# A change to a kernel

A Trainium2 kernel in Tile. Each change is traced through the code before it is run; then its result is given, and at the end why.

## The inputs

From the reference program:

~~~python
D_MODEL = 1024
BATCH = 1
SEQ = 1024
DEPTH = 1
DEC_BATCH = 1
DEC_SEQ = 1024
PAST_LEN = 128
F_WIDTH = D_MODEL
F_GROUPS = 4
F_GROUP_DIM = F_WIDTH // F_GROUPS
H_WIDTH = D_MODEL
H_ORDER = 2
N_DIR = 2
SHORT_CONV = 3
FILT_EMB = 33
FILT_BANDS = (FILT_EMB - 1) // 2
FILT_HIDDEN = 64
N_BRANCH = 2
RMS_EPS = 1e-6
DECAY_TARGET = 1e-2
FAST_DECAY_PCT = 0.3
SLOW_DECAY_PCT = 1.5
PROJ_COLS = 2 * F_WIDTH + (H_ORDER + 1) * H_WIDTH + H_WIDTH + N_BRANCH * D_MODEL
kernel_name = "fourier_hyena_gated_encoder"
_drawn_inputs = setup_inputs
def setup_inputs(seed: int = 0) -> dict:
    key = jax.random.key(seed)
    ks = jax.random.split(key, 20)
    f32 = jnp.float32
    nrm = lambda k, shape, s: jax.random.normal(k, shape, f32) * s
    base_decay = jnp.abs(jnp.linspace(math.log(DECAY_TARGET) / FAST_DECAY_PCT,
                                      math.log(DECAY_TARGET) / SLOW_DECAY_PCT,
                                      H_WIDTH, dtype=f32))
    decay = jnp.broadcast_to(base_decay, (DEPTH, N_DIR, H_ORDER, H_WIDTH))
    decay = decay + nrm(ks[11], (DEPTH, N_DIR, H_ORDER, H_WIDTH), 0.1)
    return {
        "x_prompt": nrm(ks[0], (BATCH, SEQ, D_MODEL), 1.0),
        "x_sample": nrm(ks[1], (DEC_BATCH, DEC_SEQ, D_MODEL), 1.0),
        "g_pre": 1.0 + nrm(ks[2], (DEPTH, D_MODEL), 0.02),
        "w_in": nrm(ks[3], (DEPTH, D_MODEL, PROJ_COLS), D_MODEL ** -0.5),
        "w_short": nrm(ks[4], (DEPTH, SHORT_CONV, 3 * H_WIDTH), SHORT_CONV ** -0.5),
        "filt_w1": nrm(ks[5], (DEPTH, FILT_EMB, FILT_HIDDEN), FILT_EMB ** -0.5),
        "filt_b1": nrm(ks[6], (DEPTH, FILT_HIDDEN), 0.1),
        "filt_freq1": 1.0 + nrm(ks[7], (DEPTH, FILT_HIDDEN), 0.05),
        "filt_w2": nrm(ks[8], (DEPTH, FILT_HIDDEN, FILT_HIDDEN), FILT_HIDDEN ** -0.5),
        "filt_b2": nrm(ks[9], (DEPTH, FILT_HIDDEN), 0.1),
        "filt_freq2": 1.0 + nrm(ks[10], (DEPTH, FILT_HIDDEN), 0.05),
        "filt_w3": nrm(ks[12], (DEPTH, FILT_HIDDEN, N_DIR * H_ORDER * H_WIDTH),
                       FILT_HIDDEN ** -0.5),
        "filt_decay": decay,
        "hyena_d": nrm(ks[13], (DEPTH, H_ORDER, H_WIDTH), 0.1),
        "w_fourier_out": nrm(ks[14], (DEPTH, F_WIDTH, D_MODEL), F_WIDTH ** -0.5),
        "w_hyena_out": nrm(ks[15], (DEPTH, H_WIDTH, D_MODEL), H_WIDTH ** -0.5),
        "b_merge": nrm(ks[16], (DEPTH, N_BRANCH * D_MODEL), 0.01),
        "w_out": nrm(ks[17], (DEPTH, D_MODEL, D_MODEL), D_MODEL ** -0.5),
        "g_post": 1.0 + nrm(ks[18], (DEPTH, D_MODEL), 0.02),
    }
def setup_inputs(seed=0):
    import zlib
    import numpy as np
    out = dict(_drawn_inputs(seed))
    spreads = {}
    factors = {'w_short': 4.295,
     'filt_w1': 6.69,
     'filt_b1': 8.0,
     'filt_freq1': 8.0,
     'filt_w2': 6.327,
     'filt_b2': 8.0,
     'filt_freq2': 8.0,
     'filt_w3': 6.168,
     'filt_decay': 8.0,
     'hyena_d': 3.872,
     'w_hyena_out': 4.272,
     'b_merge': 8.0,
     'g_post': 12.266,
     'w_fourier_out': 3.627}
    for name, (base, spread) in spreads.items():
        noise = np.random.default_rng([zlib.crc32(name.encode()), seed]).standard_normal(out[name].shape)
        drawn = base * np.exp(spread * noise) if base else spread * noise
        out[name] = __import__('jax').numpy.asarray(drawn.astype(out[name].dtype))
    for name, factor in factors.items():
        out[name] = (out[name] * factor).astype(out[name].dtype)
    return out
~~~

## The kernel

This version passes the check below. Parts that the changes do not touch are left out, as marked.

~~~python
import math
from contextlib import ExitStack
import numpy as np
import concourse.bass as bass
import concourse.tile as tile
from concourse import mybir
F32 = mybir.dt.float32
F32R = mybir.dt.float32r
I32 = mybir.dt.int32
AF = mybir.ActivationFunctionType
ALU = mybir.AluOpType
MUL, ADD, SUB = ALU.mult, ALU.add, ALU.subtract
P = 128
D = 1024
L = 1024
NB = 2
C8 = math.sqrt(0.5)
RMS_EPS = 1e-6
BANDS = 16
def _round12(x):
    u = np.ascontiguousarray(x, np.float32).view(np.uint32).astype(np.uint64)
    lsb = (u >> 12) & 1
    u = (u + 0x7FF + lsb) & 0xFFFFF000
    return u.astype(np.uint32).view(np.float32)
def _hl(x):
    h = _round12(x)
    l = _round12(x - h.astype(np.float64))
    return np.ascontiguousarray(np.stack([h, l], axis=1))
PAIRS = [(0, 0), (4, 0), (1, 0), (1, 1), (2, 0), (2, 1), (3, 0), (3, 1)]
def _tables():
# ... lines 31 to 64 left out
    tp = np.arange(258)
# ... lines 66 to 71 left out
    ae = np.zeros((2, 2, 258))
    ae[0, 0] = ae[1, 1] = 1.0 - 2.0 * (tp % 2)
    t["c_alt"] = ae.astype(np.float32).reshape(2, 2 * 258)
    c = np.arange(P)
# ... lines 76 to 87 left out
    f32 = np.float32
    pos = np.arange(L, dtype=f32)
    tn = pos / f32(L - 1)
    bands = np.linspace(1e-4, BANDS - 1, BANDS, dtype=f32)
    ang = (f32(2.0 * math.pi) * pos / f32(L))[:, None] * bands[None]
    z = np.concatenate([tn[:, None], np.cos(ang), -np.sin(ang)], axis=-1).astype(f32)
    order = []
    for m in range(4):
        order.append(256 * m + 128 + np.arange(P))
        order.append(256 * m + 127 - np.arange(P))
    order = np.concatenate(order)
    t["c_z"] = np.ascontiguousarray(z[order].T)
    v = np.zeros((P, 14), f32)
    v[:, 0:8] = -tn[order].reshape(8, P).T
# ... lines 102 to 108 left out
    t["c_vec"] = v
    t["c_id"] = np.eye(P, dtype=f32)
    return t
NH = 6
NF = 8
IOFF = {}
_o = 0
for _pi, (_f1, _hf) in enumerate(PAIRS):
    IOFF[_pi] = _o
    _o += 256 if _f1 == 0 else (512 if _f1 == 4 else 384)
INVW = _o
GROUPS = [(0, (0, 1)), (2, (4, 5)), (1, (2, 3)), (3, (6, 7))]
KOFF = {0: 0, 1: 6, 2: 10, 3: 14}
class Rooms:
    FIRST = ("q", "w3", "t1", "dec", "db", "x", "yl", "yh")
    def __init__(self, first, rest):
        self.first, self.rest = first, rest
    def tile(self, shape, dtype, tag, name, bufs):
        return (self.first if tag in self.FIRST else self.rest).tile(shape, dtype, tag=tag, name=name, bufs=bufs)
class K:
    def __init__(self, tc, a, dbg=None):
        self.tc, self.nc, self.a = tc, tc.nc, a
        self.dbg = dbg or {}
    def split(self, h, l, src, eng="pool", heng="act"):
        nc = self.nc
        if heng == "act":
            nc.scalar.copy(h, src)
        else:
            nc.vector.tensor_copy(h, src)
        self.sub(eng, l, src, h)
    def stt(self, eng, out, a, s, b, op0=MUL, op1=ADD):
        self.nc.vector.scalar_tensor_tensor(out, a, s, b, op0=op0, op1=op1)
    def tt(self, eng, out, a, b, op):
        e = self.nc.gpsimd if eng == "pool" else self.nc.vector
        e.tensor_tensor(out, a, b, op=op)
    def add(self, eng, out, a, b):
        self.tt(eng, out, a, b, ADD)
    def sub(self, eng, out, a, b):
        self.tt(eng, out, a, b, SUB)
    def mul(self, eng, out, a, b):
        self.tt(eng, out, a, b, MUL)
    def mm(self, out, lhsT, rhs, start, stop):
        self.nc.tensor.matmul(out, lhsT, rhs, start=start, stop=stop)
    def setup(self, ctx):
        tc, nc, a = self.tc, self.nc, self.a
        self.cp = cp = ctx.enter_context(tc.tile_pool(name="cp", bufs=1))
        self.ps = ctx.enter_context(tc.tile_pool(name="ps", bufs=2, space=bass.MemoryType.PSUM))
        self.dr = ctx.enter_context(tc.tile_pool(name="dr", bufs=1, space=bass.MemoryType.DRAM))
        def ld(name, shape, src, eng=nc.sync):
            t = cp.tile(shape, F32, name=name)
            eng.dma_start(t, src)
            return t
        self.ident = ld("ident", [P, P], a["c_id"])
        self.gpre = ld("gpre", [P, 8], a["g_pre"])
        self.vec = cp.tile([P, 14], F32, name="vec")
        self.th = cp.tile([P, 48], F32, name="th")
        self.wsh = cp.tile([P, 72], F32, name="wsh")
        self.bm = cp.tile([P, 16], F32, name="bm")
        self.invn = cp.tile([P, 16], F32, name="invn")
        self.ones = cp.tile([P, 2], F32, name="ones")
        nc.gpsimd.memset(self.ones, 1.0)
        dr = self.dr
        def dt(name, shape, dtype=F32):
            return dr.tile(shape, dtype, name=name)
        self.d_h = dt("d_h", [P, L])
        self.d_x = [[dt(f"d_x{b}_{k}", [P, L]) for k in range(8)] for b in range(NB)]
        self.d_fz = [[dt(f"d_fz{b}_{k}", [P, L]) for k in range(8)] for b in range(NB)]
# ... lines 176 to 178 left out
    def psum(self, tag, bufs, name):
        return self.ps.tile([P, 512], F32, tag=tag, name=name, bufs=bufs)
    def rstd(self, pool, out, ss, n):
        nc = self.nc
        m = pool.tile([P, n], F32, tag="rs_m", name="rs_m")
        t = pool.tile([P, n], F32, tag="rs_t", name="rs_t")
        nc.vector.tensor_scalar(m, ss, 1.0 / D, RMS_EPS, op0=MUL, op1=ADD)
        nc.vector.tensor_scalar(out.bitcast(I32), m.bitcast(I32), -0.5, float(0x5F3759DF), op0=MUL, op1=ADD)
        if n == 1:
            nc.vector.tensor_scalar(m, m, -0.5, None, op0=MUL)
            for _ in range(3):
                nc.vector.scalar_tensor_tensor(t, out, m, out, op0=MUL, op1=MUL)
                nc.vector.scalar_tensor_tensor(out, t, 1.5, out, op0=ADD, op1=MUL)
            return
        for _ in range(3):
            nc.vector.tensor_tensor(t, out, out, op=MUL)
            nc.vector.tensor_tensor(t, t, m, op=MUL)
            nc.vector.tensor_scalar(t, t, -0.5, 1.5, op0=MUL, op1=ADD)
            nc.vector.tensor_tensor(out, out, t, op=MUL)
    def sin_of(self, pool, out, src_ps, f, b, n):
        nc = self.nc
        y = pool.tile([P, 512], F32, tag=f"pp{n}", name="sy", bufs=1)
        k = pool.tile([P, 512], F32, tag=f"qp{n}", name="sk", bufs=1)
        nc.vector.tensor_scalar(y, src_ps, b, f, op0=ADD, op1=MUL)
        magic = 12582912.0
        nc.vector.tensor_scalar(k, y, 1.0 / (2 * math.pi), magic, op0=MUL, op1=ADD)
        nc.vector.tensor_scalar(k, k, -magic, None, op0=ADD)
        c1 = 6.28125
        r = 2 * math.pi - c1
        c2 = float(_round12(np.array([r]))[0])
        c3 = r - c2
        for c in (c1, c2, c3):
            self.stt("dve", y, k, -c, y)
        pi = 3.1415925
        nc.vector.tensor_scalar(y, y, pi, -pi, op0=ALU.min, op1=ALU.max)
        nc.scalar.activation(out, y, AF.Sin)
    def hidden(self, px, pf):
        nc, a, cp = self.nc, self.a, self.cp
        def t(shape, tag, dtype=F32):
            return pf.tile(shape, dtype, tag=tag, name=f"hd_{tag}", bufs=1)
        def tx(shape, name):
            return px.tile(shape, F32, tag="eo", name=name, bufs=2)
        z = px.tile([33, L], F32, tag="x", name="hd_z", bufs=3)
        nc.sync.dma_start(z, a["c_z"])
        w1 = t([33, P], "x50")
        w2 = t([64, P], "x51")
        fb = t([P, 4], "ex0")
        nc.sync.dma_start(w1, a["filt_w1"])
        nc.sync.dma_start(w2, a["filt_w2"])
        nc.sync.dma_start(fb, a["filt_fb"])
        h1, h2 = tx([P, L], "hd_1"), tx([P, L], "hd_2")
        for n in range(2):
            sl = slice(512 * n, 512 * n + 512)
            p = self.psum("mm", 4, f"ph1_{n}")
            nc.tensor.matmul(p, w1, z[:, sl], start=True, stop=True)
            self.sin_of(pf, h1[:, sl], p, fb[:, 0:1], fb[:, 1:2], n)
        for n in range(2):
            sl = slice(512 * n, 512 * n + 512)
            p = self.psum("mm", 4, f"ph2_{n}")
            nc.tensor.matmul(p, w2, h1[0:64, sl], start=True, stop=True)
            self.sin_of(pf, h2[:, sl], p, fb[:, 2:3], fb[:, 3:4], n)
        nc.sync.dma_start(self.d_h, h2)
    def xstage(self, b, px, pf, fo):
        nc, a = self.nc, self.a
        ss = px.tile([P, 8], F32, tag="ss", name=f"ss{b}")
        rs = px.tile([P, 8], F32, tag="rs", name=f"rs{b}")
        xs = []
        for m in range(8):
            if b == 0 and m < 6:
                x = pf.tile([P, D], F32, tag=("fA", "fB", "ee0", "ee1", "oo0", "oo1")[m], name=f"x0_{m}", bufs=1)
            else:
                x = px.tile([P, D], F32, tag="x", name=f"x{b}_{m}", bufs=3)
            (nc.sync if m % 2 else nc.scalar).dma_start(x, a[f"x{b}"][m * P:(m + 1) * P, :])
            sq = px.tile([P, D], F32, tag="xg", name="sq", bufs=2)
            nc.scalar.activation(sq, x, AF.Square, accum_out=ss[:, m:m + 1])
            xs.append(x)
        self.rstd(px, rs, ss, 8)
        if b == 0:
            for m in range(8):
                if m % 2:
                    nc.scalar.activation(xs[m], xs[m], AF.Copy, scale=rs[:, m:m + 1])
                else:
                    nc.vector.tensor_scalar(xs[m], xs[m], rs[:, m:m + 1], None, op0=MUL)
        xv = a[f"x{b}"].rearrange("(m p) c -> p m c", p=P)
        for k in range(8):
            if b == 0:
                xk = lambda m: xs[m][:, k * P:(k + 1) * P]
            else:
                xt = px.tile([P, 8, P], F32, tag="x", name=f"xk{b}_{k}", bufs=3)
                nc.sync.dma_start(xt, xv[:, :, k * P:(k + 1) * P])
                nc.vector.tensor_tensor(xt, xt, rs.unsqueeze(2).to_broadcast([P, 8, P]), op=MUL)
                xk = lambda m: xt[:, m]
            xg = px.tile([P, L + 2], F32, tag="xg", name=f"xg{b}_{k}", bufs=2)
            nc.gpsimd.memset(xg[:, L:L + 2], 0.0)
            for n in range(2):
                tp = self.psum("T", 2, "tpx")
                for q in range(4):
                    nc.tensor.transpose(tp[:, q * P:(q + 1) * P], xk(4 * n + q), self.ident)
                nc.scalar.activation(xg[:, 512 * n:512 * n + 512], tp, AF.Copy, scale=self.gpre[:, k:k + 1])
            nc.sync.dma_start(self.d_x[b][k], xg[:, 0:L])
            eo = px.tile([P, 2, 2, 256], F32, tag="eo", name="eo", bufs=2)
            fw = xg[:, 0:512].rearrange("p (a r) -> p r a", r=2)
            bw = xg[:, 1024:512:-1].rearrange("p (a r) -> p r a", r=2)
            self.add("dve", eo[:, 0], fw, bw)
            self.sub("pool" if b else "dve", eo[:, 1], fw, bw)
            self.split(fo["eh"][:, k], fo["el"][:, k], eo, "dve", "act")
            self.split(fo["x5h"][:, k, b:b + 1], fo["x5l"][:, k, b:b + 1], xg[:, 512:513], "dve", "dve")
    def fourier_weights(self, pw, half, late):
        nc, a = self.nc, self.a
        WE = [pw.tile([P, 8, 260], F32R, tag=f"we{i}", name=f"we{i}", bufs=1) for i in range(2)]
        WO = [pw.tile([P, 8, 256], F32R, tag=f"wo{i}", name=f"wo{i}", bufs=1) for i in range(2)]
        for k in range(8):
            w = pw.tile([P, 2, 256], F32, tag="wfv", name="wfv", bufs=2)
            nc.sync.dma_start(w.rearrange("p a b -> p (a b)"), a["w_fv"][k * P:(k + 1) * P, half * 512:half * 512 + 512])
            we = pw.tile([P, 2, 130], F32, tag="wer", name="wer", bufs=2)
            wo = pw.tile([P, 2, 128], F32, tag="wor", name="wor", bufs=2)
            self.add("dve", we[:, :, 1:128], w[:, :, 1:128], w[:, :, 255:128:-1])
            self.sub("pool", wo[:, :, 1:128], w[:, :, 1:128], w[:, :, 255:128:-1])
            nc.vector.tensor_copy(we[:, :, 0:1], w[:, :, 0:1])
            nc.vector.tensor_copy(wo[:, :, 0:1], w[:, :, 0:1])
            nc.vector.tensor_copy(we[:, :, 128:130], w[:, :, 128:129].to_broadcast([P, 2, 2]))
            wef, wof = we.rearrange("p a b -> p (a b)"), wo.rearrange("p a b -> p (a b)")
            self.split(WE[0][:, k], WE[1][:, k], wef, "dve" if late else "pool", "act")
            self.split(WO[0][:, k], WO[1][:, k], wof, "pool", "act")
        return WE, WO
    def mm3(self, out, L_, R_, start, stop):
        self.mm(out, L_[0], R_[0], start, False)
        self.mm(out, L_[0], R_[1], False, False)
        self.mm(out, L_[1], R_[0], False, stop)
    def fourier_half(self, b, half, W, fo, pf):
        nc = self.nc
        WE, WO = W
        def pair(shape, tag):
            return [pf.tile(shape, F32R, tag=f"{tag}{i}", name=f"{tag}{i}", bufs=1) for i in range(2)]
        EE, OO = pair([P, 4, 260], "ee"), pair([P, 4, 256], "oo")
        for m in range(4):
            for e, (W_, n, X_) in enumerate(((WE, 260, EE), (WO, 256, OO))):
                p = self.psum("mm", 4, f"pfv{e}")
                for k in range(8):
                    r, c0 = m // 2, P * (m % 2)
                    self.mm3(p[:, :n], (fo["eh"][:, k, e, r, c0:c0 + P], fo["el"][:, k, e, r, c0:c0 + P]),
                             (W_[0][:, k], W_[1][:, k]), k == 0, k == 7)
                self.split(X_[0][:, m], X_[1][:, m], p[:, :n], "dve", "act")
        p = self.psum("mm", 4, "pfx")
        for k in range(8):
            self.mm3(p[0:2, :260], (fo["x5h"][:, k], fo["x5l"][:, k]), (WE[0][:, k], WE[1][:, k]), k == 0, k == 7)
        X5 = pair([2, 260], "x5")
        self.split(X5[0], X5[1], p[0:2, :260], "dve", "act")
        EX, XX = pair([P, 4, 2], "ex"), pair([2, 2], "xx")
        for i in range(2):
            nc.vector.tensor_copy(EX[i], EE[i].rearrange("p m (g c) -> p m g c", g=2)[:, :, :, 128])
            nc.vector.tensor_copy(XX[i], X5[i].rearrange("p (g c) -> p g c", g=2)[:, :, 128])
        seq = fo["seq"].rearrange("p h (e m c) -> p h e m c", e=2, m=4)
        al = fo["alt"][:, b * 258:b * 258 + 258]
        def stage(np_, data, e, edge, out):
            pe = self.psum("mm", 4, "pse")[0:np_, :258]
            po = self.psum("mm", 4, "pso")[0:np_, :258]
            for m in range(4):
                last = (edge is None and m == 1) or m == 3
                self.mm3(pe if m < 2 else po, data(m), (seq[:, 0, e, m], seq[:, 1, e, m]), m % 2 == 0, last)
                if m == 1 and edge is not None:
                    self.mm(pe, edge[0], al, False, False)
                    self.mm(pe, edge[1], al, False, True)
            ev = pf.tile([P, 258], F32, tag="sev", name="sev", bufs=1)[0:np_]
            st = pf.tile([P, 514], F32, tag="sst", name="sst", bufs=1)[0:np_]
            nc.scalar.copy(ev, pe)
            self.add("dve", st[:, 0:258], ev, po)
            if e == 0:
                self.sub("dve", st[:, 512:257:-1], ev[:, 0:255], po[:, 0:255])
            else:
                self.stt("dve", st[:, 512:257:-1], ev[:, 0:255], -1.0, po[:, 0:255])
            nc.vector.tensor_copy(st[:, 513:514], st[:, 0:1])
            self.split(out[0], out[1], st, "dve", "act")
        PX = pair([2, 514], "px")
        stage(2, lambda m: (EX[0][:, m], EX[1][:, m]), 0, XX, PX)
        ch, cx = fo["chan"], fo["chx"]
        vec = self.vec
        for g in range(2):
            Pp, Qp = pair([P, 514], "pp"), pair([P, 514], "qp")
            cs = slice(130 * g, 130 * g + P)
            stage(P, lambda m: (EE[0][:, m, cs], EE[1][:, m, cs]), 0, (X5[0][:, cs], X5[1][:, cs]), Pp)
            co = slice(P * g, P * g + P)
            stage(P, lambda m: (OO[0][:, m, co], OO[1][:, m, co]), 1, None, Qp)
            A = pf.tile([P, 1026], F32, tag="fA", name="fA", bufs=1)
            B = pf.tile([P, 1026], F32, tag="fB", name="fB", bufs=1)
            gg = 2 * half + g
            for n in range(2):
                w = (258, 256)[n]
                ns = slice(258 * n, 258 * n + w)
                pr, qr = (Pp[0][:, ns], Pp[1][:, ns]), (Qp[0][:, ns], Qp[1][:, ns])
                px_ = (PX[0][:, ns], PX[1][:, ns])
                pP = self.psum("X", 2, "pP")[:, :w]
                self.mm3(pP, (ch[:, 0, 0:P], ch[:, 1, 0:P]), pr, True, False)
                self.mm(pP, cx[:, 0, g, :], px_[0], False, False)
                self.mm(pP, cx[:, 0, g, :], px_[1], False, True)
                pQ = self.psum("X", 2, "pQ")[:, :w]
                self.mm3(pQ, (ch[:, 0, P:2 * P], ch[:, 1, P:2 * P]), qr, True, False)
                self.mm(pQ, ch[:, 0, 2 * P:3 * P], pr[0], False, False)
                self.mm(pQ, ch[:, 0, 2 * P:3 * P], pr[1], False, False)
                self.mm(pQ, cx[:, 1, g, :], px_[0], False, False)
                self.mm(pQ, cx[:, 1, g, :], px_[1], False, True)
                Ps = pf.tile([P, 258], F32, tag="fPs", name="fPs", bufs=2)
                Pm = pf.tile([P, 258], F32, tag="fPm", name="fPm", bufs=1)
# ... lines 382 to 384 left out
                w = (258, 255)[n]
                r = slice(0, w)
                self.stt("dve", A[:, t0:t0 + w], pQ[:, r], vec[:, 10:11], Ps[:, r])
                self.add("dve", B[:, t0:t0 + w], pQ[:, r], Pm[:, r])
                w = (258, 254)[n]
                r = slice(0, w)
                self.stt("dve", A[:, 1024 - t0:1024 - t0 - w:-1], pQ[:, r], vec[:, 11:12], Ps[:, r])
                self.stt("dve", B[:, 1024 - t0:1024 - t0 - w:-1], pQ[:, r], vec[:, 12:13], Pm[:, r])
            nc.sync.dma_start(self.d_fz[b][2 * gg], A[:, 0:1024])
            nc.sync.dma_start(self.d_fz[b][2 * gg + 1], B[:, 0:1024])
    def phase_fourier(self):
        tc, nc, a = self.tc, self.nc, self.a
        with ExitStack() as es:
            px = es.enter_context(tc.tile_pool(name="px", bufs=1))
            pw = es.enter_context(tc.tile_pool(name="fw", bufs=1))
            pe = es.enter_context(tc.tile_pool(name="fe", bufs=1))
            pc = es.enter_context(tc.tile_pool(name="fc", bufs=1))
            pf = es.enter_context(tc.tile_pool(name="ff", bufs=1))
            fo = {}
            fo["x5h"] = pe.tile([P, 8, 2], F32R, name="x5h")
            fo["x5l"] = pe.tile([P, 8, 2], F32R, name="x5l")
            fo["seq"] = pc.tile([P, 2, 8 * 258], F32R, name="seq")
            fo["alt"] = pc.tile([2, 2 * 258], F32R, name="alt")
            fo["chan"] = pc.tile([P, 2, 3 * P], F32R, name="chan")
            fo["chx"] = pc.tile([2, 2, 2, P], F32R, name="chx")
            for t in ("x5h", "x5l"):
                nc.vector.tensor_scalar(fo[t].rearrange("p a b -> p (a b)"), self.ident[:, 0:16], 0.0, None, op0=MUL)
            for b in range(NB):
                fo["eh"] = pe.tile([P, 8, 2, 2, 256], F32R, tag="eh", name="eh")
                fo["el"] = pe.tile([P, 8, 2, 2, 256], F32R, tag="el", name="el")
                if b == 0:
                    self.hidden(px, pf)
                self.xstage(b, px, pf, fo)
                for half in ((0, 1), (1, 0))[b]:
                    if b == 0 or half == 0:
                        W = self.fourier_weights(pw, half, b + half > 0)
                    if b + half == 0:
                        nc.sync.dma_start(self.vec, a["c_vec"])
                        nc.gpsimd.dma_start(fo["seq"], a["c_seq"])
                        nc.gpsimd.dma_start(fo["alt"], a["c_alt"])
                        nc.gpsimd.dma_start(fo["chan"], a["c_chan"])
                        nc.gpsimd.dma_start(fo["chx"].rearrange("p a b c -> p (a b c)"), a["c_chx"])
                    self.fourier_half(b, half, W, fo, pf)
    def butterfly(self, ws, xp, xm):
        nc = self.nc
        def t(name):
            return ws.tile([P, 4, P], F32, tag="b", name=name, bufs=4)
        s = ws.tile([P, 2, 2, P], F32, tag="ez", name="bs", bufs=1)
        b0, b2, b1, b3 = t("b0"), t("b2"), t("b1"), t("b3")
        out = {0: b0}
        def split(g, b):
            h = ws.tile([P, 4, P], F32R, tag="bh", name="bh", bufs=2)
            l = ws.tile([P, 4, P], F32R, tag="bl", name="bl", bufs=2)
            self.split(h, l, b, "dve", "act")
            out[g] = (h, l)
        self.add("dve", s, xp[:, :, 0:2], xp[:, :, 2:4])
        self.add("dve", b0[:, 0::2], s[:, :, 0], s[:, :, 1])
        self.sub("dve", b0[:, 1::2], s[:, :, 0], s[:, :, 1])
        self.sub("dve", b2[:, 0:2], xp[:, 0, 0:2], xp[:, 0, 2:4])
        self.sub("dve", b2[:, 2], xp[:, 1, 3], xp[:, 1, 1])
        self.sub("dve", b2[:, 3], xp[:, 1, 0], xp[:, 1, 2])
        split(2, b2)
        if xm is xp:
            de, do, sgn = b2[:, 1], b2[:, 2], -1.0
            se, so = s[:, 0, 1], s[:, 1, 1]
        else:
            sm = ws.tile([P, 2, 2, P], F32, tag="y", name="bs2", bufs=1)
            self.add("dve", sm[:, :, 0], xm[:, :, 1], xm[:, :, 3])
            self.sub("dve", sm[:, :, 1], xm[:, :, 1], xm[:, :, 3])
            de, do, sgn = sm[:, 0, 1], sm[:, 1, 1], 1.0
            se, so = sm[:, 0, 0], sm[:, 1, 0]
        e0, o0, e2, o2 = xm[:, 0, 0], xm[:, 1, 0], xm[:, 0, 2], xm[:, 1, 2]
        self.stt("dve", b1[:, 0], de, C8, e0)
        self.stt("dve", b1[:, 3], do, C8 * sgn, o0)
        self.stt("dve", b1[:, 1], se, C8, e2)
        self.stt("dve", b1[:, 2], so, -C8, o2, MUL, SUB)
        split(1, b1)
        self.stt("dve", b3[:, 0], de, -C8, e0)
        self.stt("dve", b3[:, 3], do, -C8 * sgn, o0)
        self.stt("dve", b3[:, 1], se, C8, e2, MUL, SUB)
        self.stt("dve", b3[:, 2], so, -C8, o2)
        split(3, b3)
        return out
    def forward(self, g, pairs, B, name):
        X = self.psum("X", 2, name).rearrange("p (h r c) -> p h r c", h=2, r=2)
        if g == 0:
            for i in range(2):
                for r in range(2):
                    o = (2 * i + r) * P
                    self.mm(X[:, i, r], self.cfw0[:, o:o + P], B[:, 2 * r + i], True, True)
            return X
        h, l = B
        cf = self.cfwd
        def tab(pr, k):
            o = (2 * (pr - 2) + k) * P
            return cf[:, 0, o:o + P], cf[:, 1, o:o + P]
        for i, pr in enumerate(pairs):
            self.mm3(X[:, i], tab(pr, 0), (h[:, 0:2], l[:, 0:2]), True, False)
            self.mm3(X[:, i], tab(pr, 1), (h[:, 2:4], l[:, 2:4]), False, True)
        return X
    def filter_taps(self, n, ct, ws):
        nc, a = self.nc, self.a
        w3 = ws.tile([P, 256], F32, tag="w3", name="w3", bufs=1)
        nc.sync.dma_start(w3[0:64], a["filt_w3"][n, ct])
        nc.sync.dma_start(w3[64:128], a["filt_w3"][n, ct])
        w3s = ws.tile([P, 2, 256], F32R, tag="t1", name="w3s", bufs=1)
        w3h, w3l = w3s[:, 0], w3s[:, 1]
        self.split(w3h, w3l, w3, "dve", "act")
        dec = ws.tile([P, 256], F32, tag="dec", name="dec", bufs=1)
        nc.sync.dma_start(dec, a["filt_decay"][n, ct].partition_broadcast(P))
        nc.scalar.activation(dec, dec, AF.Abs)
        T = [ws.tile([P, 4, 2, P], F32, tag="x", name=f"T{i}", bufs=4) for i in range(2)]
        acc = ws.tile([P, 2, 2, P], F32, tag="yl", name="acc", bufs=2)
        accf = acc.rearrange("p a d c -> p a (d c)")
        for m in range(4):
            ps = self.psum("T", 2, "pft").rearrange("p (a c) -> p a c", a=2)
            ex = ws.tile([P, 2, 256], F32, tag="yh", name="ex", bufs=2)
            for i in range(2):
                q = 2 * m + i
                self.mm(ps[:, i], self.hid[:, q * P:(q + 1) * P], w3h, True, False)
                self.mm(ps[:, i], self.hid[:, q * P:(q + 1) * P], w3l, False, True)
                nc.scalar.activation(ex[:, i], dec, AF.Exp, scale=self.vec[:, q:q + 1])
                Tm = T[i][:, m].rearrange("p d c -> p (d c)")
# ... lines 508 to 511 left out
        db = ws.tile([P, P], F32, tag="db", name="db", bufs=1)
# ... lines 513 to 524 left out
    def filter_spectrum(self, n, ct, T, ws):
        nc = self.nc
        E = ws.tile([P, 4, 2, P], F32, tag="t4", name="fE", bufs=2)
        O = ws.tile([P, 4, 2, P], F32, tag="t4", name="fO", bufs=2)
        self.add("dve", E, T[0], T[1])
        self.sub("dve", O, T[0], T[1])
        xp = ws.tile([P, 2, 4, P], F32, tag="q", name="xp", bufs=2)
        xm = ws.tile([P, 2, 4, P], F32, tag="u", name="xm", bufs=1)
# ... lines 533 to 536 left out
        B = self.butterfly(ws, xp, xm)
        for g, pairs in GROUPS:
            X = self.forward(g, pairs, B[g], "pXf")
            ns = 6 if g == 0 else 4
            kt = ws.tile([P, 6, P], F32, tag="k", name="kt", bufs=2)
            tmp = ws.tile([P, 2, 2, P], F32, tag="tt", name="ktmp", bufs=4)
# ... lines 543 to 548 left out
            else:
                for i, pr in enumerate(pairs):
                    R, I = X[:, i, 0], X[:, i, 1]
# ... lines 552 to 556 left out
                    if i == 0:
                        t2 = ws.tile([P, P], F32, tag="y", name="kt2", bufs=1)
# ... lines 559 to 564 left out
    def open_x(self, ctx):
        self.wp = ctx.enter_context(self.tc.tile_pool(name="wp", bufs=1))
        self.xp = ctx.enter_context(self.tc.tile_pool(name="xp", bufs=1))
    def load_x(self, b):
        nc = self.nc
        self.xh, self.xl = [], []
        for k in range(8):
            h = self.xp.tile([P, L], F32R, tag=f"xh{k}", name=f"xh{b}_{k}", bufs=1)
            l = self.xp.tile([P, L], F32R, tag=f"xl{k}", name=f"xl{b}_{k}", bufs=1)
            for n in range(2):
                t, nb = (("w", 2), ("gt", 3))[n]
                r = self.wp.tile([P, 512], F32, tag=t, name="xr", bufs=nb)
# ... lines 577 to 581 left out
    def inproj(self, sec, mt):
        nc, a = self.nc, self.a
        ps = [self.psum("mm", 4, f"pin{n}") for n in range(2)]
        for q in range(2):
            r = self.wp.tile([P, 512], F32, tag="w", name="wr", bufs=2)
            nc.sync.dma_start(r, a["w_in"][sec, mt][:, 512 * q:512 * q + 512])
            h = self.wp.tile([P, 4, P], F32R, tag="wh", name="wh", bufs=2)
            l = self.wp.tile([P, 4, P], F32R, tag="wl", name="wl", bufs=2)
# ... lines 590 to 596 left out
    def conv(self, sec, ct, ws, name):
        nc = self.nc
        ps = self.inproj(sec, ct)
        out = ws.tile([P, L], F32, tag="u" if sec == 1 else "x", name=name, bufs=1 if sec == 1 else 4)
        w = lambda j: self.wsh[:, ((sec - 1) * 8 + ct) * 3 + j:((sec - 1) * 8 + ct) * 3 + j + 1]
        H = 512
# ... lines 603 to 611 left out
    def spill_gate(self, b, sec, ct, ws):
        nc = self.nc
        ps = self.inproj(sec, ct)
        for n in range(2):
            s = slice(512 * n, 512 * n + 512)
            t = self.wp.tile([P, 512], F32, tag="gt", name="gt", bufs=3)
            if sec:
                nc.scalar.copy(t, ps[n])
            else:
                f = self.wp.tile([P, 512], F32, tag="gt", name="fz", bufs=3)
# ... lines 622 to 625 left out
    def conv_front(self, u, ws):
        nc = self.nc
        u4 = u.rearrange("p (n s) -> p n s", n=4)
        eo = ws.tile([P, 2, 4, P], F32, tag="t4", name="eo4", bufs=2)
        self.add("dve", eo[:, 0], u4[:, :, P:2 * P], u4[:, :, P - 1::-1])
        self.sub("dve", eo[:, 1], u4[:, :, P:2 * P], u4[:, :, P - 1::-1])
        xt = ws.tile([P, 2, 4, P], F32, tag="t4", name="xt", bufs=2)
# ... lines 633 to 638 left out
    def conv_back(self, n, ct, B, ws):
        nc = self.nc
        ci = self.cinv
        T = {}
        for g, pairs in GROUPS:
            X = self.forward(g, pairs, B[g], "pX")
            ns = 6 if g == 0 else 4
            kt = ws.tile([P, 6, P], F32, tag="k", name="k", bufs=2)
            o = KOFF[g] * P
            nc.sync.dma_start(kt[:, 0:ns].rearrange("p a b -> p (a b)"), self.d_k[n][ct][:, o:o + ns * P])
            t1 = ws.tile([P, 2, 2, P], F32, tag="t1", name="t1", bufs=1)
            t2 = ws.tile([P, 2, 2, P], F32, tag="t2", name="t2", bufs=1)
# ... lines 651 to 657 left out
            Y = ws.tile([P, 2, 2, P], F32, tag="y", name="y", bufs=1)
            self.add("dve", Y[:, :, 0], t1[:, :, 0], t2[:, :, 1])
            self.sub("dve", Y[:, :, 1], t2[:, :, 0], t1[:, :, 1])
            yh = ws.tile([P, 2, 2, P], F32R, tag="yh", name="yh", bufs=2)
            yl = ws.tile([P, 2, 2, P], F32R, tag="yl", name="yl", bufs=2)
# ... lines 663 to 665 left out
            for r in range(2):
                for i, pr in enumerate(pairs):
                    w = (yh[:, i, r], yl[:, i, r])
                    o = IOFF[pr]
                    if g == 0:
                        out = T4[:, r::2]
                        if i == 0:
                            R = [ci[:, hl, o + r * P:o + r * P + P].unsqueeze(1).to_broadcast([P, 2, P]) for hl in range(2)]
                        else:
                            R = [ci[:, hl, o + r * 256:o + r * 256 + 256].rearrange("p (a b) -> p a b", a=2)
                                 for hl in range(2)]
                    elif r == 0:
                        out = T4[:, 0::3]
                        R = [ci[:, hl, o + P:o + 3 * P].rearrange("p (a b) -> p a b", a=2) for hl in range(2)]
                    else:
                        out = T4[:, 1:3]
                        R = [ci[:, hl, o:o + 2 * P].rearrange("p (a b) -> p a b", a=2) for hl in range(2)]
                    self.mm3(out, w, R, i == 0, i == 1)
            def tt(name):
                return ws.tile([P, 512], F32, tag="tt", name=name, bufs=4)
# ... lines 686 to 688 left out
            elif g == 3:
                S_, D_ = tt("S"), T[1]
                self.add("dve", S_, T[1], Tp)
                self.sub("dve", D_, T[1], Tp)
                ez = ws.tile([P, 2, 256], F32, tag="ez", name="ez", bufs=1)
                self.sub("dve", ez[:, 0], D_[:, 0:256], S_[:, 256:512])
                self.add("dve", ez[:, 1], D_[:, 0:256], S_[:, 256:512])
            else:
                U, V = tt("U"), T[0]
                self.add("dve", U, T[0], Tp)
                self.sub("dve", V, T[0], Tp)
        q = ws.tile([P, 4, 2, P], F32, tag="q", name="q", bufs=2)
# ... lines 701 to 705 left out
        y = ws.tile([P, 4, 256], F32, tag="q", name="yc", bufs=2)
# ... lines 707 to 709 left out
    def gate(self, n, ct, y, g):
        c = n * 8 + ct
        self.stt("dve", g, y, self.invn[:, c:c + 1], g, MUL, MUL)
        return g
    def phase_main(self, nct=8, nb=NB, nf=16):
        tc, nc, a = self.tc, self.nc, self.a
        with ExitStack() as es:
            pool = lambda n: es.enter_context(tc.tile_pool(name=n, bufs=1))
            mf, wa, wb, mi = pool("mf"), pool("wa"), pool("wb"), pool("mi")
            ws = Rooms(wa, wb)
            self.hid = ws.tile([P, L], F32R, tag="q", name="hid", bufs=2)
            hid = ws.tile([P, L], F32, tag="q", name="hidr", bufs=2)
# ... lines 722 to 726 left out
            self.cfw0 = mf.tile([P, 4 * P], F32, name="cfw0")
            self.cfwd = mf.tile([P, 2, 12 * P], F32R, name="cfwd")
# ... lines 729 to 736 left out
            for i in range(nf):
# ... lines 738 to 742 left out
                if i == min(2, nf - 1):
                    self.cinv = mi.tile([P, 2, INVW], F32R, name="cinv")
# ... lines 745 to 749 left out
    def branch(self, b, nct, ws):
# ... lines 751 to 755 left out
        Z, X = {}, {}
        def front(i):
            n, c = steps[i]
            src = self.conv(1, c, ws, "v") if n == 0 else Z.pop(c)
            return self.conv_front(src, ws)
        def gates(i):
            n, c = steps[i]
            x = self.conv(2 + n, c, ws, f"x{n + 1}")
            if n:
                early = b == 0 and c < NH
                ps = None if early else self.inproj(4, c)
                for q in range(2):
                    sg = self.wp.tile([P, 512], F32, tag="gt", name="sg", bufs=3)
# ... lines 769 to 773 left out
        B = front(0)
        gates(0)
        for i, (n, c) in enumerate(steps):
# ... lines 777 to 781 left out
            B = nxt
# ... lines 783 to 792 left out
    def phase_out(self):
        tc, nc, a = self.tc, self.nc, self.a
        wp, xp = self.wp, self.xp
        with ExitStack() as es:
            pool = lambda n: es.enter_context(tc.tile_pool(name=n, bufs=1))
            sp, op, oc = pool("sp"), pool("op"), pool("oc")
            gp = oc.tile([P, D], F32, name="gp")
            nc.sync.dma_start(gp, a["g_post"][0].partition_broadcast(P))
            woh = [oc.tile([P, D], F32R, name=f"woh{k}") for k in range(8)]
            wol = [oc.tile([P, D], F32R, name=f"wol{k}") for k in range(8)]
            def load_wo(k):
                for n in range(2):
                    s = slice(512 * n, 512 * n + 512)
                    r = oc.tile([P, 512], F32, tag="wor", name="wor", bufs=2)
                    nc.sync.dma_start(r, a["w_out"][k * P:(k + 1) * P, s])
                    self.split(woh[k][:, s], wol[k][:, s], r, "pool", "act")
            for b in range(NB):
                for half in range(2):
                    ts = slice(512 * half, 512 * half + 512)
                    S = {}
                    SH = [xp.tile([P, 2, 512], F32R, tag=f"xh{k}", name=f"sh{k}", bufs=1) for k in range(8)]
                    SL = [xp.tile([P, 2, 512], F32R, tag=f"xl{k}", name=f"sl{k}", bufs=1) for k in range(8)]
                    for i, nm in enumerate("fh"):
                        for k in range(8):
                            r = wp.tile([P, 512], F32, tag="gt", name="sr", bufs=3)
# ... lines 818 to 821 left out
                    M = []
                    for dt in range(8):
                        y = {}
                        for nm, w, sec, gi in (("f", "w_fo", 5, dt), ("h", "w_ho", 6, 8 + dt)):
                            ps = self.psum("mm", 4, f"py{nm}")
                            for q in range(2):
                                r = wp.tile([P, 512], F32, tag="w", name="wr", bufs=2)
                                nc.sync.dma_start(r, a[w][dt][:, 512 * q:512 * q + 512])
                                h = wp.tile([P, 4, P], F32R, tag="wh", name="wh", bufs=2)
                                l = wp.tile([P, 4, P], F32R, tag="wl", name="wl", bufs=2)
# ... lines 832 to 836 left out
                            g = wp.tile([P, 512], F32, tag="gt", name="g", bufs=3)
# ... lines 838 to 842 left out
                        mh = sp.tile([P, 512], F32R, tag=f"mh{dt}", name=f"mh{dt}")
                        ml = sp.tile([P, 512], F32R, tag=f"ml{dt}", name=f"ml{dt}")
# ... lines 845 to 851 left out
                    for tt in range(4):
                        c = slice(P * tt, P * tt + P)
                        row = 512 * half + P * tt
                        x = op.tile([P, D], F32, tag="x", name="xr", bufs=2)
                        nc.sync.dma_start(x, a[f"x{b}"][row:row + P, :])
                        ss = op.tile([P, 2], F32, tag="ss", name="ss", bufs=2)
                        s1 = op.tile([P, 1], F32, tag="s1", name="s1", bufs=2)
                        rs = op.tile([P, 1], F32, tag="rs", name="rs", bufs=2)
                        ps = [self.psum("mm", 4, f"po{n}") if tt < 2 else self.psum(("X", "T")[n], 2, f"po{n}")
                              for n in range(2)]
                        o = op.tile([P, D], F32, tag="o", name="o", bufs=2)
# ... lines 863 to 875 left out
def _chan_order():
    o = []
    for g in range(4):
        o.append(256 * g + np.arange(P))
        o.append(256 * g + np.concatenate([[128], 256 - np.arange(1, P)]))
    return np.concatenate(o)
def _arrange(inp):
    A = np.ascontiguousarray
# ... lines 884 to 897 left out
    fb = np.stack([inp[n][0] for n in ("filt_freq1", "filt_b1", "filt_freq2", "filt_b2")], axis=1)
# ... lines 899 to 909 left out
def _body(tc, a):
    with ExitStack() as ctx:
        k = K(tc, a)
        k.setup(ctx)
        k.phase_fourier()
        k.open_x(ctx)
        k.phase_main()
        k.phase_out()
def kernel(**inputs):
# ... lines 919 to 926 left out
    for n, v in arrs.items():
        feed[f"in_{n}"] = v
        a[n] = nc.dram_tensor(f"in_{n}", v.shape, mybir.dt.from_np(v.dtype), kind="ExternalInput").ap()
    for b in range(NB):
        a[f"y{b}"] = nc.dram_tensor(f"y{b}", (L, D), F32, kind="ExternalOutput").ap()
# ... lines 932 to 936 left out
~~~

## The check

Each version is built for the chip and then run in the instruction-level simulator with its race detector on. The run must end, and the outputs must be finite and agree with the reference within bounds. A version can fail by a data race, a semaphore race, a deadlock, NaN or inf, wrong values, a read of memory that it has not written, or a refusal by the build. The simulator fills memory that was never written with NaN and refuses most reads of bytes that still belong to an earlier tile. Tile gives a tile its slot at its first write; tiles of one tag take their slots in the order in which the code first writes them, while other ready work may be reordered; a deadlock over slots is found when the kernel is built.

## Change 1, to the kernel above

~~~diff
--- before.py
+++ after.py
@@ -158,8 +158,8 @@
             t = cp.tile(shape, F32, name=name)
             eng.dma_start(t, src)
             return t
-        self.ident = ld("ident", [P, P], a["c_id"])
-        self.gpre = ld("gpre", [P, 8], a["g_pre"])
+        self.ident = ld("ident", [P, P], a["c_id"], nc.gpsimd)
+        self.gpre = ld("gpre", [P, 8], a["g_pre"], nc.gpsimd)
         self.vec = cp.tile([P, 14], F32, name="vec")
         self.th = cp.tile([P, 48], F32, name="th")
         self.wsh = cp.tile([P, 72], F32, name="wsh")
@@ -180,8 +180,8 @@
         return self.ps.tile([P, 512], F32, tag=tag, name=name, bufs=bufs)
     def rstd(self, pool, out, ss, n):
         nc = self.nc
-        m = pool.tile([P, n], F32, tag="rs_m", name="rs_m")
-        t = pool.tile([P, n], F32, tag="rs_t", name="rs_t")
+        m = pool.tile([P, n], F32, tag=f"rm{n}", name="rs_m", bufs=2)
+        t = pool.tile([P, n], F32, tag=f"rt{n}", name="rs_t", bufs=2)
         nc.vector.tensor_scalar(m, ss, 1.0 / D, RMS_EPS, op0=MUL, op1=ADD)
         nc.vector.tensor_scalar(out.bitcast(I32), m.bitcast(I32), -0.5, float(0x5F3759DF), op0=MUL, op1=ADD)
         if n == 1:
@@ -195,10 +195,8 @@
             nc.vector.tensor_tensor(t, t, m, op=MUL)
             nc.vector.tensor_scalar(t, t, -0.5, 1.5, op0=MUL, op1=ADD)
             nc.vector.tensor_tensor(out, out, t, op=MUL)
-    def sin_of(self, pool, out, src_ps, f, b, n):
-        nc = self.nc
-        y = pool.tile([P, 512], F32, tag=f"pp{n}", name="sy", bufs=1)
-        k = pool.tile([P, 512], F32, tag=f"qp{n}", name="sk", bufs=1)
+    def sin_of(self, y, k, out, src_ps, f, b):
+        nc = self.nc
         nc.vector.tensor_scalar(y, src_ps, b, f, op0=ADD, op1=MUL)
         magic = 12582912.0
         nc.vector.tensor_scalar(k, y, 1.0 / (2 * math.pi), magic, op0=MUL, op1=ADD)
@@ -212,32 +210,33 @@
         pi = 3.1415925
         nc.vector.tensor_scalar(y, y, pi, -pi, op0=ALU.min, op1=ALU.max)
         nc.scalar.activation(out, y, AF.Sin)
-    def hidden(self, px, pf):
-        nc, a, cp = self.nc, self.a, self.cp
-        def t(shape, tag, dtype=F32):
-            return pf.tile(shape, dtype, tag=tag, name=f"hd_{tag}", bufs=1)
-        def tx(shape, name):
-            return px.tile(shape, F32, tag="eo", name=name, bufs=2)
-        z = px.tile([33, L], F32, tag="x", name="hd_z", bufs=3)
-        nc.sync.dma_start(z, a["c_z"])
-        w1 = t([33, P], "x50")
-        w2 = t([64, P], "x51")
-        fb = t([P, 4], "ex0")
-        nc.sync.dma_start(w1, a["filt_w1"])
-        nc.sync.dma_start(w2, a["filt_w2"])
-        nc.sync.dma_start(fb, a["filt_fb"])
-        h1, h2 = tx([P, L], "hd_1"), tx([P, L], "hd_2")
+    def hidden(self, layer, px, pf):
+        nc, a = self.nc, self.a
+        if layer == 0:
+            self.hw = w = pf.tile([P, P], F32, tag="sst", name="hd_w", bufs=1)
+            self.hfb = pf.tile([P, 4], F32, name="hd_fb", bufs=1)
+            self.h1 = out = [pf.tile([P, 512], F32, tag=f"px{n}", name="hd_1", bufs=1) for n in range(2)]
+            z = px.tile([33, L], F32, tag="x", name="hd_z", bufs=3)
+            nc.sync.dma_start(z, a["c_z"])
+            nc.scalar.dma_start(w[0:33], a["filt_w1"])
+            nc.scalar.dma_start(self.hfb, a["filt_fb"])
+            nc.gpsimd.dma_start(w[64:128], a["filt_w2"])
+            w, src = w[0:33], [z[:, 0:512], z[:, 512:1024]]
+            y, k = [[pf.tile([P, 512], F32, tag=f"{t}p{n}", name=f"s{t}", bufs=1 + (t == "p")) for n in range(2)]
+                    for t in "qp"]
+        else:
+            h2 = px.tile([P, L], F32, tag="eo", name="hd_2", bufs=2)
+            out = [h2[:, 0:512], h2[:, 512:1024]]
+            w, src = self.hw[64:128], [h[64:128] for h in self.h1]
+            y, k = [pf.tile([P, 1026], F32, tag=t, name="s" + t, bufs=1) for t in ("fA", "fB")]
+            y, k = [[t[:, 0:512], t[:, 512:1024]] for t in (y, k)]
         for n in range(2):
-            sl = slice(512 * n, 512 * n + 512)
-            p = self.psum("mm", 4, f"ph1_{n}")
-            nc.tensor.matmul(p, w1, z[:, sl], start=True, stop=True)
-            self.sin_of(pf, h1[:, sl], p, fb[:, 0:1], fb[:, 1:2], n)
-        for n in range(2):
-            sl = slice(512 * n, 512 * n + 512)
-            p = self.psum("mm", 4, f"ph2_{n}")
-            nc.tensor.matmul(p, w2, h1[0:64, sl], start=True, stop=True)
-            self.sin_of(pf, h2[:, sl], p, fb[:, 2:3], fb[:, 3:4], n)
-        nc.sync.dma_start(self.d_h, h2)
+            p = self.psum("mm", 4, "phd")
+            nc.tensor.matmul(p, w, src[n], start=True, stop=True)
+            self.sin_of(y[n], k[n], out[n], p, self.hfb[:, 2 * layer:2 * layer + 1],
+                        self.hfb[:, 2 * layer + 1:2 * layer + 2])
+        if layer:
+            nc.sync.dma_start(self.d_h, h2)
     def xstage(self, b, px, pf, fo):
         nc, a = self.nc, self.a
         ss = px.tile([P, 8], F32, tag="ss", name=f"ss{b}")
@@ -252,7 +251,11 @@
             sq = px.tile([P, D], F32, tag="xg", name="sq", bufs=2)
             nc.scalar.activation(sq, x, AF.Square, accum_out=ss[:, m:m + 1])
             xs.append(x)
-        self.rstd(px, rs, ss, 8)
+            if b == 0 and m % 4 == 3:
+                self.rstd(px, rs[:, m - 3:m + 1], ss[:, m - 3:m + 1], 4)
+        if b:
+            self.rstd(px, rs, ss, 8)
+        self.rs = rs
         if b == 0:
             for m in range(8):
                 if m % 2:
@@ -266,12 +269,12 @@
             else:
                 xt = px.tile([P, 8, P], F32, tag="x", name=f"xk{b}_{k}", bufs=3)
                 nc.sync.dma_start(xt, xv[:, :, k * P:(k + 1) * P])
-                nc.vector.tensor_tensor(xt, xt, rs.unsqueeze(2).to_broadcast([P, 8, P]), op=MUL)
+                nc.gpsimd.tensor_tensor(xt, xt, rs.unsqueeze(2).to_broadcast([P, 8, P]), op=MUL)
                 xk = lambda m: xt[:, m]
             xg = px.tile([P, L + 2], F32, tag="xg", name=f"xg{b}_{k}", bufs=2)
             nc.gpsimd.memset(xg[:, L:L + 2], 0.0)
             for n in range(2):
-                tp = self.psum("T", 2, "tpx")
+                tp = self.psum("mm", 4, "tpx") if b else self.psum("T", 2, "tpx")
                 for q in range(4):
                     nc.tensor.transpose(tp[:, q * P:(q + 1) * P], xk(4 * n + q), self.ident)
                 nc.scalar.activation(xg[:, 512 * n:512 * n + 512], tp, AF.Copy, scale=self.gpre[:, k:k + 1])
@@ -305,20 +308,22 @@
         self.mm(out, L_[0], R_[0], start, False)
         self.mm(out, L_[0], R_[1], False, False)
         self.mm(out, L_[1], R_[0], False, stop)
-    def fourier_half(self, b, half, W, fo, pf):
+    def fourier_half(self, b, half, W, fo, px, pf):
         nc = self.nc
         WE, WO = W
-        def pair(shape, tag):
-            return [pf.tile(shape, F32R, tag=f"{tag}{i}", name=f"{tag}{i}", bufs=1) for i in range(2)]
+        def pair(shape, tag, bufs=1):
+            return [pf.tile(shape, F32R, tag=f"{tag}{i}", name=f"{tag}{i}", bufs=bufs) for i in range(2)]
         EE, OO = pair([P, 4, 260], "ee"), pair([P, 4, 256], "oo")
-        for m in range(4):
-            for e, (W_, n, X_) in enumerate(((WE, 260, EE), (WO, 256, OO))):
+        for e, (W_, n, X_) in enumerate(((WE, 260, EE), (WO, 256, OO))):
+            for m in range(4):
                 p = self.psum("mm", 4, f"pfv{e}")
                 for k in range(8):
                     r, c0 = m // 2, P * (m % 2)
                     self.mm3(p[:, :n], (fo["eh"][:, k, e, r, c0:c0 + P], fo["el"][:, k, e, r, c0:c0 + P]),
                              (W_[0][:, k], W_[1][:, k]), k == 0, k == 7)
                 self.split(X_[0][:, m], X_[1][:, m], p[:, :n], "dve", "act")
+        if b + half == 0:
+            self.hidden(1, px, pf)
         p = self.psum("mm", 4, "pfx")
         for k in range(8):
             self.mm3(p[0:2, :260], (fo["x5h"][:, k], fo["x5l"][:, k]), (WE[0][:, k], WE[1][:, k]), k == 0, k == 7)
@@ -331,8 +336,8 @@
         seq = fo["seq"].rearrange("p h (e m c) -> p h e m c", e=2, m=4)
         al = fo["alt"][:, b * 258:b * 258 + 258]
         def stage(np_, data, e, edge, out):
-            pe = self.psum("mm", 4, "pse")[0:np_, :258]
-            po = self.psum("mm", 4, "pso")[0:np_, :258]
+            pe = self.psum("T", 2, "pse")[0:np_, :258]
+            po = self.psum("T", 2, "pso")[0:np_, :258]
             for m in range(4):
                 last = (edge is None and m == 1) or m == 3
                 self.mm3(pe if m < 2 else po, data(m), (seq[:, 0, e, m], seq[:, 1, e, m]), m % 2 == 0, last)
@@ -353,10 +358,13 @@
         stage(2, lambda m: (EX[0][:, m], EX[1][:, m]), 0, XX, PX)
         ch, cx = fo["chan"], fo["chx"]
         vec = self.vec
+        PP = []
         for g in range(2):
-            Pp, Qp = pair([P, 514], "pp"), pair([P, 514], "qp")
             cs = slice(130 * g, 130 * g + P)
-            stage(P, lambda m: (EE[0][:, m, cs], EE[1][:, m, cs]), 0, (X5[0][:, cs], X5[1][:, cs]), Pp)
+            PP.append(pair([P, 514], "pp", 2))
+            stage(P, lambda m: (EE[0][:, m, cs], EE[1][:, m, cs]), 0, (X5[0][:, cs], X5[1][:, cs]), PP[g])
+        for g in range(2):
+            Pp, Qp = PP[g], pair([P, 514], "qp")
             co = slice(P * g, P * g + P)
             stage(P, lambda m: (OO[0][:, m, co], OO[1][:, m, co]), 1, None, Qp)
             A = pf.tile([P, 1026], F32, tag="fA", name="fA", bufs=1)
@@ -413,18 +421,20 @@
                 fo["eh"] = pe.tile([P, 8, 2, 2, 256], F32R, tag="eh", name="eh")
                 fo["el"] = pe.tile([P, 8, 2, 2, 256], F32R, tag="el", name="el")
                 if b == 0:
-                    self.hidden(px, pf)
+                    self.hidden(0, px, pf)
                 self.xstage(b, px, pf, fo)
                 for half in ((0, 1), (1, 0))[b]:
                     if b == 0 or half == 0:
                         W = self.fourier_weights(pw, half, b + half > 0)
                     if b + half == 0:
                         nc.sync.dma_start(self.vec, a["c_vec"])
+                        for t in ("seq", "chan"):
+                            nc.gpsimd.tensor_copy(fo[t][:, 0, 0:1], self.rs[:, 7:8])
                         nc.gpsimd.dma_start(fo["seq"], a["c_seq"])
                         nc.gpsimd.dma_start(fo["alt"], a["c_alt"])
                         nc.gpsimd.dma_start(fo["chan"], a["c_chan"])
                         nc.gpsimd.dma_start(fo["chx"].rearrange("p a b c -> p (a b c)"), a["c_chx"])
-                    self.fourier_half(b, half, W, fo, pf)
+                    self.fourier_half(b, half, W, fo, px, pf)
     def butterfly(self, ws, xp, xm):
         nc = self.nc
         def t(name):
~~~

### Trace

1. The diff in order.
   - `ld` for `ident`, `gpre`: the queue becomes `nc.gpsimd`.
   - `rstd`: tags `rm{n}`, `rt{n}`, two slots each.
   - `sin_of`: takes `y`, `k` from its caller.
   - `hidden`: split into layer 0 and layer 1; tiles under `sst`, `hd_fb`, `px0/1`, `qp0/1`, `pp0/1`, `fA`, `fB`, `eo`, `x`; layer 1 works on partitions 64:128.
   - `xstage`: for b=0, `rstd` runs per four columns; `self.rs` is kept; the b=1 multiply moves to GpSimd; b=1 transposes use PSUM tag `mm`.
   - `fourier_half`: `e` becomes the outer loop; `hidden(1)` follows the projections; `stage` uses PSUM tag `T`; `pp` has two slots, and both even stages run first.
   - `phase_fourier`: one-column copies into `seq` and `chan` before their loads; the new signature is called.

2. Constant loads. `ident` and `gpre` keep shape and destination; only the issuer differs. Both sides are F32 and there is no transpose, which the GpSimd queue can carry. Tile still tracks the write against the `tensor_scalar` read of `ident`. Closed.

3. `rstd` at b=0. Does a call read an unwritten `ss` column? At m=3 the slice is `ss[:, 0:4]`, whose columns were filled by `accum_out=ss[:, m:m + 1]` for m=0..3. At m=7 it is `ss[:, 4:8]`, filled for m=4..7. Every column of `rs` is thus written before the scale loop. At m=4, 5 and 6 no call is made. The `n == 1` branch is not taken for 4, so the generic loop runs on [P,4] operands. For b=1, `if b:` calls it once with 8. Tags `rm4` and `rm8` have one shape each. Closed.

4. Layer 0 of `hidden`. `w[0:33]` receives `filt_w1`, formerly [33,128], and `w[64:128]` receives `filt_w2`, formerly [64,128]: 33 and 64 rows of a [128,128] tile, so both shapes fit. Rows 33..63 stay unwritten; are they read? The operands are `w[0:33]` and `self.hw[64:128]` only. No NaN row is touched.
   `for t in "qp"` gives `y` the tags `qp0`, `qp1` with one slot and `k` the tags `pp0`, `pp1` with `1 + True` = 2 slots, which agrees with `pair([P, 514], "pp", 2)`. Each n has its own scratch, and `h1[n]` is written whole by the Sin.

5. Layer 1 partitions. `src = h[64:128]` and `w = self.hw[64:128]` both start at partition 64 with K=64. The Trainium skill (TensorE) allows row positions 0/32/64/96 following the operands' starts, so this is legal. Do rows 64:128 of `h1` hold the same hidden units as rows 0:64? Layer 0 produces 128 rows from the 128 columns of `filt_w1`, with a 128-row `fb`. The filling of columns 64..127 lies in `_arrange`, left out. The 128-wide weight suggests copies: `filt_w2` is also 128 wide, for 64 hidden units, and `filter_taps` puts the same `w3` in both halves. Nothing printed contradicts it; a residual doubt stays.
   Coefficients: layer 0 takes columns 0,1 and layer 1 columns 2,3 as `f, b`, as before.

6. Slots shared with long-lived tiles. `hd_w` holds `sst` and `h1` holds `px0/1` until `hidden(1)`. Could an earlier claimant of these tags wait on them forever? The next `sst` writer is `st` in the first `stage`, and the next `px` writer is the split into `PX`; both stand after `self.hidden(1, px, pf)`. Layer 1's scratch takes `fA`, `fB` after `x0_0`, `x0_1` have been transposed, and A and B take them later. `h2` takes `eo` after the eight b=0 `eo` tiles, and its store into `d_h` frees it before b=1 needs the tag. `z` takes `x` first, with `x0_6`, `x0_7` filling the other two slots. No cycle appears.

7. PSUM. Tags are `mm` 4, `T` 2, `X` 2: eight banks, unchanged. In `stage`, `pe` and `po` occupy both `T` slots. The next stage's `pe` waits for `nc.scalar.copy(ev, pe)`, and its `po` for the add and the `po` subtract or `stt`; none needs another `T` tile. The b=0 transposes used `T` earlier and were evacuated. In `mm` the b=0 half=0 sequence is eight `pfv`, two `phd`, one `pfx`, each evacuated by its own split or `sin_of`. Each b=1 `tpx` is evacuated by its activation. Two live tiles never share a bank.

8. Reordered stages. First trip: `PP[0]` takes slot 0 of `pp0/1` once layer 0's `k` leaves room, and `PP[1]` the other. In the second loop g=0 reads `PP[0]`, g=1 reads `PP[1]`. `qp` has one slot: g=1's Qp waits for g=0's pQ matmuls, which depend on nothing from g=1. In the next half `PP[0]` waits for the older readers. `EE` and `OO` hold the same values with `e` outside: EE is complete after four trips, OO after eight. The `last` logic and edge matmuls are unchanged.

9. GpSimd additions. `nc.gpsimd.tensor_tensor(xt, xt, rs...)` reads and writes SBUF, with no PSUM operand, over [P,8,128]. `tensor_copy(fo[t][:, 0, 0:1], self.rs[:, 7:8])` is [P,1] to [P,1] in SBUF. Is column 0 left with a wrong value? The following loads of `c_seq` and `c_chan` cover the whole tiles and are ordered behind the copy by Tile as write after write. They are GpSimd DMAs, which the skill's DMA page requires for a cast into float32r. `self.rs` at that point is b=0's tile, before b=1 claims the tag.

10. Space, in bytes per partition, padded to 32.
   - cp 1248.
   - px: x 12288, xg 8256, eo 8192, ss and rs 64, rm/rt 256 = 29056.
   - fw: 16640 + 16384 + 4096 + 2112 + 2048 = 41280.
   - fe: 65536 + 128 = 65664.
   - fc: 16512 + 2080 + 3072 + 2048 = 23712.
   - ff: ee 8320, oo 8192, x5 2112, ex 64, xx 64, sev 1056, sst 2080, px 4160, pp 8320, qp 4160, fA/fB 8256, fPs 2112, fPm 1056, hd_fb 32 = 49984.
   
   The sum is 210944. About 208 KiB is usable, leaving about 1,900. The doubled `pp` fits, unless unseen lines hold another tile.

11. Weighing. No slot cycle, unwritten read or unordered access was found. The riskiest new access is `h[64:128]` in layer 1: written by layer 0's full-height Sin, its contents rest on the unseen arrangement of `filt_w1`. SBUF is tight too, with about 1,900 bytes left by the printed tiles. The long-held `sst` and `px` tiles close because `hidden(1)` precedes `stage(2, ...)`. The forecast is that the check passes.

Verdict before the run: it passes the check (chance of passing: 85 in 100).

### Result

The version passed the check.

## Why change 1 passed

A near version deadlocked:

~~~text
DeadlockException: Deadlock detected!
Tile x1_0_1702 (needed by I-1703, InstDMACopy from kernel.py::251) is waiting for a slot of tag 'x' of pool 'px' (bufs=3); all of that tag's slots are held by hd_z_228, x0_6_286, x0_7_290.
Tile xg0_2_362 (needed by I-363, InstMemset from kernel.py::273) is waiting for a slot of tag 'xg' of pool 'px' (bufs=2); all of that tag's slots are held by xg0_0_318, xg0_1_340.
Tile eo_333 (needed by I-334, InstTensorTensor from kernel.py::143) is waiting for a slot of tag 'eo' (without tag= or offset=, a tile's tag is its name) of pool 'px' (bufs=2); all of that tag's slots are held by hd_1_229, hd_2_230.
[cut]
~~~

From that version to this one (the hunks that bear on the fault; 5 others are left out):

~~~diff
--- before.py
+++ after.py
@@ -214,29 +214,28 @@
         nc, a = self.nc, self.a
         if layer == 0:
-            self.hz = px.tile([P, L], F32, tag="x", name="hd_z", bufs=3)
-            self.h1 = px.tile([P, L], F32, tag="eo", name="hd_1", bufs=2)
-            self.h2 = px.tile([P, L], F32, tag="eo", name="hd_2", bufs=2)
+            self.hw = w = pf.tile([P, P], F32, tag="sst", name="hd_w", bufs=1)
             self.hfb = pf.tile([P, 4], F32, name="hd_fb", bufs=1)
-            nc.sync.dma_start(self.hz[0:33], a["c_z"])
-            nc.sync.dma_start(self.hz[64:128, 0:P], a["filt_w2"])
-            nc.sync.dma_start(self.h2[0:33, 0:P], a["filt_w1"])
-            nc.sync.dma_start(self.hfb, a["filt_fb"])
-        if layer == 0:
-            y, k = [[pf.tile([P, 512], F32, tag=f"{t}p{n}", name=f"s{t}", bufs=1 + (t == "p")) for n in range(2)] for t in "qp"]
+            self.h1 = out = [pf.tile([P, 512], F32, tag=f"px{n}", name="hd_1", bufs=1) for n in range(2)]
+            z = px.tile([33, L], F32, tag="x", name="hd_z", bufs=3)
+            nc.sync.dma_start(z, a["c_z"])
+            nc.scalar.dma_start(w[0:33], a["filt_w1"])
+            nc.scalar.dma_start(self.hfb, a["filt_fb"])
+            nc.gpsimd.dma_start(w[64:128], a["filt_w2"])
+            w, src = w[0:33], [z[:, 0:512], z[:, 512:1024]]
+            y, k = [[pf.tile([P, 512], F32, tag=f"{t}p{n}", name=f"s{t}", bufs=1 + (t == "p")) for n in range(2)]
+                    for t in "qp"]
         else:
+            h2 = px.tile([P, L], F32, tag="eo", name="hd_2", bufs=2)
+            out = [h2[:, 0:512], h2[:, 512:1024]]
+            w, src = self.hw[64:128], [h[64:128] for h in self.h1]
             y, k = [pf.tile([P, 1026], F32, tag=t, name="s" + t, bufs=1) for t in ("fA", "fB")]
             y, k = [[t[:, 0:512], t[:, 512:1024]] for t in (y, k)]
         for n in range(2):
-            s = slice(512 * n, 512 * n + 512)
             p = self.psum("mm", 4, "phd")
-            if layer == 0:
-                nc.tensor.matmul(p, self.h2[0:33, 0:P], self.hz[0:33, s], start=True, stop=True)
-                out = self.h1
-            else:
-                nc.tensor.matmul(p, self.hz[64:128, 0:P], self.h1[64:128, s], start=True, stop=True)
-                out = self.h2
-            self.sin_of(y[n], k[n], out[:, s], p, self.hfb[:, 2 * layer:2 * layer + 1], self.hfb[:, 2 * layer + 1:2 * layer + 2])
+            nc.tensor.matmul(p, w, src[n], start=True, stop=True)
+            self.sin_of(y[n], k[n], out[n], p, self.hfb[:, 2 * layer:2 * layer + 1],
+                        self.hfb[:, 2 * layer + 1:2 * layer + 2])
         if layer:
-            nc.sync.dma_start(self.d_h, self.h2)
+            nc.sync.dma_start(self.d_h, h2)
     def xstage(self, b, px, pf, fo):
         nc, a = self.nc, self.a
~~~

The riskiest point is what layer 0 of `hidden` leaves alive until `self.hidden(1, px, pf)`, which `fourier_half` calls only after the projections over all eight `k`. Here `h1` sits under `px0`/`px1` and the weights under `sst`; the next writers of those tags are in the first `stage`, after `hidden(1)`. `h2 = px.tile([P, L], F32, tag="eo", name="hd_2", bufs=2)` is created only in layer 1, so both `eo` slots serve `xstage` first. `z` is last read by layer 0's matmuls and returns its `x` slot early.

The near version wrote `self.h1` and `self.h2` (which carried `filt_w1`) in layer 0, both under `eo`. The message shows it: `eo_333` waits while `hd_1_229, hd_2_230` hold every slot. By the code, `eo` never gets written, so `xg0_0` and `xg0_1` stay held and `xg0_2_362` waits. No `eh` slice and no projection can then form, and the matmuls of `hidden(1)`, which would free `hd_1`, take their `mm` slots only after the `pfv` tiles of those projections; its Sin into `hd_2` also needs `fA`/`fB`, held by `x0_0`/`x0_1` until the `k` = 7 transposes. That closes the cycle. `hd_z` held `filt_w2` for layer 1, and `x0_6` and `x0_7` are held until their `k` = 7 transposes, so `x1_0_1702` waits behind the same knot.

The rule, from the message and code: a one-tag slot frees only after its tile's last access. Chip behaviour: not run.

The trace in hindsight. The forecast was right. Step 6 decided it: `hidden(1)` precedes the next writers of `sst` and `px`, and `h2` takes `eo` only after the eight b=0 `eo` tiles. Step 8 is false where it says "once layer 0's `k` leaves room": `pp0` has two slots and layer 0 fills one, so `PP[0]` can take the other without waiting. Step 10 recounts to 210944 bytes, about 1,900 below the usable space of about 208 KiB. Step 5 rested on the left-out `_arrange` for rows 64:128 of `h1`; the pass settles that doubt for the simulator's values, and the build settles the room question of step 10.

To carry over. When a computation is split so its second half runs after a later stage, list every tile that lives across the gap and check that the stage between needs no more slots of those tags than are left free, including tags whose release depends on that stage.
